# A change to a kernel

A Trainium2 kernel in raw Bass. Each change is traced through the code before it is run; then its result is given, and at the end why.

## The inputs

From the reference program:

~~~python
D_MODEL = 1024
BATCH = 1
SEQ = 256
DEPTH = 1
D_FF = 2816
F_GROUPS = 4
F_GROUP_CH = 128
F_WIDTH = F_GROUPS * F_GROUP_CH
DA_HEADS = 4
DA_HEAD_DIM = 64
DA_V_DIM = 2 * DA_HEAD_DIM
QK_WIDTH = DA_HEADS * 2 * DA_HEAD_DIM
V_WIDTH = DA_HEADS * DA_V_DIM
GATE_WIDTH = 2 * D_MODEL
IN_WIDTH = F_WIDTH + 2 * QK_WIDTH + V_WIDTH + GATE_WIDTH
REL_BUCKETS = 32
REL_MAX_DIST = 128
Q_BLOCK = 128
NORM_EPS = 1e-6
SUBLN_EPS = 1e-5
DEPTH_2 = 2
CHUNK = 64
N_A_LAYERS = DEPTH_2 // 2
N_B_LAYERS = DEPTH_2 - N_A_LAYERS
A_WIDTH = 2 * D_MODEL
A_GROUP_LEN = 128
A_HEAD_CH = 128
A_HEADS = A_WIDTH // A_HEAD_CH
B_HEAD_DIM = 64
B_HEADS = D_MODEL // B_HEAD_DIM
B_WIDTH = B_HEADS * B_HEAD_DIM
B_PREV_CHUNKS = 8
B_BAND = (B_PREV_CHUNKS + 1) * CHUNK
B_LEFT_PAD = B_PREV_CHUNKS * CHUNK
REL_CLIP = 256
N_REL = 2 * REL_CLIP + 1
EPS = 1e-6
NEG_INF = -1e30
_drawn_inputs = setup_inputs
def setup_inputs(seed=0):
    out = dict(first_inputs(seed))
    for name, value in second_inputs(seed + 1).items():
        if name != "x":
            out[name + "_2"] = value
    return out
def setup_inputs(seed=0):
    import zlib
    import numpy as np
    out = dict(_drawn_inputs(seed))
    spreads = {}
    factors = {'ffn1_norm': 4.879,
     'mix_norm': 2.947,
     'lambda_k1': 8.0,
     'lambda_q2': 8.0,
     'subln_g': 7.006,
     'ffn2_norm': 6.946,
     'a_norm_g_2': 3.753,
     'a_ln_g_2': 8.0,
     'a_ln_b_2': 8.0,
     'kv_norm_g_2': 8.0,
     'b_norm_g_2': 8.0,
     'final_norm_g_2': 2.843}
    for name, (base, spread) in spreads.items():
        noise = np.random.default_rng([zlib.crc32(name.encode()), seed]).standard_normal(out[name].shape)
        drawn = base * np.exp(spread * noise) if base else spread * noise
        out[name] = __import__('jax').numpy.asarray(drawn.astype(out[name].dtype))
    for name, factor in factors.items():
        out[name] = (out[name] * factor).astype(out[name].dtype)
    return out
~~~

## The kernel

This version passes the check below. Parts that the changes do not touch are left out, as marked.

~~~python
import itertools
from contextlib import ExitStack
import numpy as np
import concourse.bass as bass
from concourse import mybir
from concourse.alu_op_type import AluOpType as ALU
P = 128
TOK = 256
NT = TOK // P
D = 1024
KD = D // P
BC = 256
FF = 2816
NF = FF // BC
HEADS1, VDIM1, DH = 4, 128, 64
HEADS2 = 16
AW = 2048
CHUNK = 64
# ... lines 19 to 23 left out
BUCKETS = list(range(15, -1, -1)) + list(range(17, 32))
# ... lines 25 to 35 left out
for _i in range(NF):
    BLOCKS += [("ffn2", "gate", _i), ("ffn2", "up", _i)] + [("ffn2", "down", _i - 1)] * (_i > 0)
BLOCKS += [("ffn2", "down", NF - 1)]
# ... lines 39 to 45 left out
NTH = {b: n for n, b in enumerate(BLOCKS)}
# ... lines 47 to 50 left out
for _n, _b in enumerate(BLOCKS):
    _of_slot[_n % NRAW] += 32 if _b[1] == "yab" else 16
    LANDED.append(_of_slot[_n % NRAW])
H0 = {"ffn1": 0, "gates": 11, "ffn2": 15, "gmlp": 26, "chunk": 34}
ACT_B0 = {"gates": 0, "gmlp": 4}
PAIR0 = {"mixin": 1, "ffn2": 2, "vgate": 3, "chunk": 7, "chunk2": 8}
WIDE1 = range(2, 10)
WIDE = [("ffn1", k, i) for i in WIDE1 for k in ("gate", "up")] + [("ffn1", "gate", NF - 1)]
WIDE += [("mixin", k, 0) for k in ("q", "k", "uf")] + [("mixin", k, 1) for k in ("q", "k", "uf")]
WIDE += [("gates", k, i) for i in range(4) for k in ("ga", "gb")]
# ... lines 61 to 67 stand in the diff
RS_COL = {("norm", g, t): (32 + 2 * g + t, 1) for g in (0, 1) for t in range(NT)}
RS_COL |= {("head", 0): (74, 4), ("head", 1): (74, 4)}
RS_COL |= {("norm", 2, t): (36 + t, 1) for t in range(NT)}
RS_COL |= {(what, t): (c + t, 1) for t in range(NT) for what, c in (("first", 104), ("pair", 106))}
# ... lines 72 to 80 left out
SEMS = {
    "hi": "hi parts of weight blocks", "lo": "lo parts of weight blocks", "used": "weight blocks multiplied",
    "x_in00": "x of token tile 0 loaded, its first half", "x_in01": "its second half",
    "x_in10": "x of token tile 1 loaded, its first half", "x_in11": "its second half",
    "first0": "first half of weight block 0 loaded", "first1": "first half of weight block 1 loaded",
    "xf0": "x^T of token tile 0 times the first gain, first half", "xf1": "its second half",
    "xf2": "that of token tile 1, first half", "xf3": "its second half",
    "gc_ps": "first gain by features in a bank", "gc": "and in SBUF", "rb": "powers of the first norm along columns",
    "hi_first": "hi part of the first half of block 1",
    "const_in": "lambda vectors, subln gain and DFT matrices loaded",
    "gain0": "norm gains loaded into GAIN[0]", "gain1": "norm gains loaded into GAIN[1]",
    "ident": "identity (2 steps)", "half": "the exponent -1/2",
    "pair0": "pairs of blocks multiplied for token tile 0", "pair_silu": "first gate of the second layer, tile 0",
    "pair_h": "and its h",
    "acc_end": "banks of ACC that TensorE has ended (3 a phase; the last one, at the end its last half, counts in used)",
    "end_gain": "halves of the last gain in banks", "end_xg": "last norm: a half row of X times the gain",
    "end_row": "and times the power", "end_q": "quarters of the last half row", "end_var": "all but the last quarter row in its variance",
    "res": "half rows of X that took ACC", "ssq": "half rows squared", "var": "variances for GpSimd",
    "rsqrt": "powers by GpSimd", "xn": "half rows normalised", "xt_ps": "banks of transposed rows",
    "xt_hi": "their hi parts", "xt_lo": "their lo parts", "out_done": "output stored",
    "silu": "first gate (bank G) -> SA", "silu_first": "token tile 0 of the very first one", "h_first": "and of its h", "h_half": "first half of the last h of the first layer", "act_b": "second gate (bank U) -> SB", "h": "h in SBUF",
    "wide": "wide blocks half multiplied", "u_half": "last u block half multiplied", "wide_r": "right halves of their banks -> SBUF",
    "wide_sum": "left halves added to them (2 a block)",
    "last_u": "second gate, first half of the last block of a phase", "last_h": "its h", "last_hh": "hi part", "last_hl": "lo part",
    "f_h": "first half of the last h of the second layer", "f_hh": "its hi part", "f_hl": "its lo part",
    "a_ms": "mixed tokens times silu(z)",
    "g_half": "first half of the last attention branch", "g_o": "it gated", "g_h": "its h", "g_hh": "hi part", "g_hl": "lo part",
    "warm": "tables loaded ahead", "hh": "hi part of h", "hl": "lo part of h", "hT": "h of token-major blocks transposed",
    "yab_f": "Fourier half of a yab block multiplied", "gated_f": "Fourier branch gated", "gated_o": "attention branch gated",
    "bias_pos": "positions, bucket table and steps loaded", "bias_rel": "steps of bias_prepare",
    "bias_sign": "ScalarE's signs of key - query - step", "bias_prod": "its products of them with head 3's rises",
    "bias_dve": "VectorE's sums (3 heads a step)", "bias_acc": "GpSimd's additions for head 3",
    "bias_out": "heads 0 and 1 -> SBUF",
    "lam": "VectorE's steps of lambda", "lam_act": "exponentials of lambda",
    "m_q": "Q -> SBUF", "m_v": "V -> SBUF", "m_uf": "Fourier input -> SBUF",
    "m_s": "score banks", "m_add": "bias added", "m_max": "row maxima", "m_neg": "negated maxima",
    "m_exp": "exponentials", "m_rcp": "1 / row sums", "m_c2": "lambda / row sum", "m_t2": "second softmax scaled",
    "m_attn": "attention rows", "m_pT_ps": "attention transposed", "m_pT": "and in SBUF", "m_pv": "attention * V",
    "m_on": "o -> SBUF", "m_sq": "o squared", "m_ssq": "sums of o squared", "m_onn": "o normalised (4 a step)",
    "m_oT": "o transposed", "m_oT_hi": "its hi part", "m_oT_lo": "its lo part",
    "m_t1_ps": "half of the channel DFT", "m_t1a": "token tile 0 of all of it in SBUF (3)", "m_t1b": "token tile 1 (3)",
    "m_ft_ps": "half of the token DFT, cosine and sine part", "m_ft_cos": "all of the cosine part in SBUF (2)",
# ... lines 123 to 132 stand in the diff
    "b_neg": "negated maxima (2)", "b_exp": "exponentials (8)", "b_rcp": "1 / row sums", "b_p": "rows times them (2)",
    "b_pT_ps": "probabilities transposed (3)", "b_pTa": "banks G, U of them in SBUF (2)", "b_pTb": "bank R",
    "b_pv": "(probabilities * V)^T", "b_sz": "silu(z)",
}
def build(nc, T, out):
# ... lines 138 to 140 left out
    with ctx:
        KB = 1024
        cursor = [-(-nc.sbuf_base // 64) * 64]
        def at(name, cols, dt, offset):
            return nc.alloc_sbuf_tensor_at(name, [P, cols], dt, offset=offset)
# ... lines 146 to 149 left out
        def sb(name, cols, dt=f32):
            return at(name, cols, dt, region(4 * cols))
# ... lines 152 to 157 left out
        HH_LAST, HL_LAST = at("h_hi_last", 512, f32r, xn1), at("h_lo_last", 512, f32r, xn1 + 2 * KB)
# ... lines 159 to 164 left out
        OSQ = at("o_squared", 512, f32, cursor[0] - 2 * KB)
        IDENT = sb("ident", P)
        ST = sb("stats", 112)
        HALF = sb("minus_half", 4)
        r0 = region(16 * KB)
        XK_ALL = at("xTk", 2 * KD * TOK, f32r, r0)
        XK = [XK_ALL[:, c * KD * TOK:(c + 1) * KD * TOK] for c in range(2)]
        FT = [at("fourierT_hi", 4 * TOK, f32r, r0), at("fourierT_lo", 4 * TOK, f32r, r0 + 4 * KB)]
        OT = [at("attnT_hi", 4 * TOK, f32r, r0 + 8 * KB), at("attnT_lo", 4 * TOK, f32r, r0 + 12 * KB)]
        VG = at("v_gelu", NT * AW, f32, r0)
        a0 = region(44 * KB)
        B1 = at("bias1", HEADS1 * NT * TOK, f32, a0)
        QT1, KT1 = at("qT1", 512, f32, a0 + 8 * KB), at("kT1", 512, f32, a0 + 10 * KB)
        V1 = [at("v1a", 512, f32, a0 + 12 * KB), at("v1b", 512, f32, a0 + 14 * KB)]
        UF = at("ufT", 512, f32, a0 + 16 * KB)
        CC = at("dft_ch", 2 * NCH, f32, a0 + 18 * KB + 512)
        CS = at("dft_tok", NT * TOK, f32, a0 + 20 * KB)
        PT1 = [at("attnT_a", 512, f32, a0 + 23 * KB), at("attnT_b", 512, f32, a0 + 25 * KB)]
        SUBG = at("subln", VDIM1, f32, a0 + 27 * KB)
        LQ = at("lambda_in", 4 * DH, f32, a0 + 27 * KB + 512)
        REL = at("rel", NT * TOK, f32, a0 + 29 * KB)
        FTS = REL
        BTMP = at("bias_step", 2 * 512, f32, a0 + 31 * KB)
        PROD = [BTMP[:, b * 512:(b + 1) * 512] for b in range(2)]
        XTF, XTN = at("xT_first", NT * D, f32, r0 + 8 * KB), at("xT_normed", NT * D, f32, r0)
        SGN = [at(f"bias_sign{b}", 512, f32, r0 + b * 2 * KB) for b in range(4)]
        BASE = at("bias_base", HEADS1, f32, a0 + 43 * KB + 512)
        STAB = at("step_table", NSTEP * 5, f32, a0 + 39 * KB)
# ... lines 193 to 201 stand in the diff
        WG, WU = at("wide_gate", 512, f32, a0 + 20 * KB), at("wide_up", 512, f32, a0 + 22 * KB)
        HB = at("bias2", HEADS2 * TOK, f32, a0)
        PTB = at("probsT", 4 * 3 * P, f32, a0 + 16 * KB)
        V2 = [at(f"v2_{b}", 512, f32, a0 + (22 + 2 * b if b < 3 else 36) * KB) for b in range(4)]
        HH2 = [at(f"h_hi_c{b}", 512, f32r, a0 + (28 + 2 * b) * KB) for b in range(2)]
        HL2 = [at(f"h_lo_c{b}", 512, f32r, a0 + (32 + 2 * b) * KB) for b in range(2)]
        KT2, QT2 = SB, GAIN[0][:, 0:512]
        G, U, M, R = [ctx.enter_context(nc.psum_tensor(n, [P, 512], f32)) for n in ("pG", "pU", "pM", "pR")]
# ... lines 210 to 212 left out
        S = {n: ctx.enter_context(nc.semaphore("s_" + n)) for n in SEMS}
        full = [ctx.enter_context(nc.semaphore(f"s_full{s}")) for s in range(NRAW)]
        def v3(ap, a):
            return ap.rearrange("p (a c) -> p a c", a=a)
# ... lines 217 to 222 left out
        w_in, a_in, w_kv, w_qz = T["w_in"][0], T["a_w_in_2"][0], T["w_kv_2"], T["b_w_qz_2"][0]
        COLS = {("ffn1", "gate"): (T["ffn1_wg"][0], 0), ("ffn1", "up"): (T["ffn1_wu"][0], 0),
                ("ffn2", "gate"): (T["ffn2_wg"][0], 0), ("ffn2", "up"): (T["ffn2_wu"][0], 0),
# ... lines 226 to 230 left out
        ROWS = {("ffn1", "down"): T["ffn1_wd"][0], ("gates", "wout"): T["w_out"][0], ("ffn2", "down"): T["ffn2_wd"][0],
                ("gmlp", "aout"): T["a_w_out_2"][0], ("chunk", "bout"): T["b_w_out_2"][0]}
        def load_block(sp, n):
# ... lines 234 to 239 left out
            if kind == "yab":
                dst = v3(RAW[s][:, :], KD)
                sp.dma_start(dst[:, 0:4, :], cols_of(T["w_fourier_out"][0], i)).then_inc(full[s], 16)
                sp.dma_start(dst[:, 4:8, :], cols_of(T["w_attn_out"][0], i)).then_inc(full[s], 16)
# ... lines 244 to 249 left out
        def load_half(sp, n, half):
            w, j = COLS[BLOCKS[n][:2]]
            rows = slice(4 * half, 4 * half + 4)
            sp.dma_start(v3(RAW[n][:, :], KD)[:, rows, :], cols_of(w, j + BLOCKS[n][2])[:, rows, :]).then_inc(
                full[n] if half else S[f"first{n}"], 16)
        def hi_half(act, half):
            act.wait_ge(*((full[1], LANDED[1]) if half else (S["first1"], 16)))
            c = slice(half * KD * BC // 2, (half + 1) * KD * BC // 2)
            op = act.activation(HI[1][:, c], RAW[1][:, c], ACT.Copy)
# ... lines 259 to 268 left out
        def hi(act, n):
            if n < NB:
# ... lines 271 to 273 left out
                act.activation(HI[n % NHL][:, :], RAW[n % NRAW][:, :], ACT.Copy).then_inc(S["hi"], 1)
# ... lines 275 to 291 left out
        def load_x(engine, t, c):
            engine.dma_start(X[:, t * D + c * 512:t * D + (c + 1) * 512],
                             T["x"][0, t * P:(t + 1) * P, c * 512:(c + 1) * 512]).then_inc(S[f"x_in{t}{c}"], 16)
        def load_gain_first(engine):
            engine.dma_start(G8, T[GAINS[0]][0].rearrange("(k p) -> k p", p=P)).then_inc(S["gain0"], 16)
        def load_gain(sp, n):
# ... lines 298 to 301 left out
            sp.dma_start(GAIN[n % 2][:, :], w.partition_broadcast(P)).then_inc(S[f"gain{n % 2}"], 16)
        def to_features(pe, n, bank, x, k0=0, nk=KD, half_way=0, other=None, first_half=None, other_free=None):
# ... lines 304 to 319 left out
        def wide_to_features(pe, b, banks, free, x=None):
# ... lines 321 to 333 left out
        def summed(b, f):
            return S["wide_sum"], 2 * NTHW[b] + f + 1
        def to_tokens(pe, n, bank, x, tiles=range(NT), half_way=0, ks=range(KD)):
# ... lines 337 to 347 left out
        def pair_to_tokens(pe, n, bank, x, t, half_way=0, ks=range(KD)):
# ... lines 349 to 359 left out
        CONTRACT = {"ffn1": "down", "gates": "wout", "ffn2": "down", "gmlp": "aout", "chunk": "bout"}
        COUNT = {"ffn1": NF, "gates": 4, "ffn2": NF, "gmlp": 8, "chunk": 4}
# ... lines 362 to 365 left out
        def contract_part(pe, ph, i, t, halves=(0, 1), rs=range(2)):
# ... lines 367 to 369 left out
            for r in rs:
                hh, hl = (h[:, r * TOK + t * P:r * TOK + (t + 1) * P] for h in (xh, xl))
                for m, (a, w) in enumerate(((hh, wh), (hh, wl), (hl, wh))):
# ... lines 373 to 376 left out
        def contract_end(pe, half):
# ... lines 378 to 380 left out
            for r in range(2):
                hh, hl = (h[:, r * TOK + P:(r + 1) * TOK] for h in (xh, xl))
                for m, (a, w) in enumerate(((hh, wh), (hh, wl), (hl, wh))):
# ... lines 384 to 393 left out
        def contract_last(pe, ph, q=None):
# ... lines 395 to 397 left out
            contract_ready(pe, ph, b)
            contract_part(pe, ph, b, 0, (0,)).then_inc(S["acc_end"], 1)
# ... lines 400 to 407 stand in the diff
        def xt_bank(q, b):
            return (XBANK_B if q == 5 else XBANK_M if q in (1, 4) else XBANK)[b]
        def transposes(pe, q, t):
            g = q if q < 3 else q + 1
            for half in range(2):
                b = 2 * t + half
                pe.wait_ge(S["xn"], rows_done(g, t, half))
                for k in range(4):
                    c = t * D + (4 * half + k) * P
                    end = pe.transpose(xt_bank(q, b)[:, k * P:(k + 1) * P], XN[:, c:c + P], IDENT[:, :])
                end.then_inc(S["xt_ps"], 1)
        def busy(pe, n):
            for _ in range(n):
                pe.matmul(ACC[2][:, 0:P], IDENT[:, :], IDENT[:, :], start=True, stop=True)
# ... lines 422 to 426 left out
        def x_transposes(pe, t, half):
            b = 2 * t + half
            pe.wait_ge(S[f"x_in{t}{half}"], 16)
            for k in range(4):
                c = t * D + (4 * half + k) * P
                end = pe.transpose(XBANK[b][:, k * P:(k + 1) * P], X[:, c:c + P], IDENT[:, :])
            end.then_inc(S["xt_ps"], 1)
        def power_row(pe, t):
            c = RS_COL["norm", 0, t][0]
            pe.wait_ge(S["rsqrt"], RS_ORDER.index(("norm", 0, t)) + 1)
            pe.transpose(RB[t], ST[:, c:c + 1].broadcast_to([P, P]), IDENT[:, :]).then_inc(S["rb"], 1)
        def pe_start(pe):
# ... lines 439 to 441 left out
            pe.transpose(ACC[1][:, 0:KD], G8, IDENT[0:KD, 0:KD]).then_inc(S["gc_ps"], 1)
# ... lines 443 to 476 left out
        def pe_ffn(pe, ph, q, after=None):
# ... lines 478 to 637 left out
        def pe_gates(pe):
# ... lines 639 to 643 left out
            def branches(i, banks, free, other=None):
# ... lines 645 to 648 left out
                to_features(pe, n, banks[0], FT, 0, 4).then_inc(S["yab_f"], 1)
# ... lines 650 to 652 left out
                if other:
                    to_features(pe, n, banks[1], OT, 4, 4, other=other, first_half="g_half").then_inc(S["used"], 1)
                else:
                    to_features(pe, n, banks[1], OT, 4, 4).then_inc(S["used"], 1)
# ... lines 657 to 675 left out
            contract(pe, "gates", 1)
            wide("ga", 3, sums("gb", 2))
# ... lines 678 to 690 stand in the diff
            wh, wl = v3(HI[n % NHL][:, :], KD), v3(LO[n % NHL][:, :], KD)
            o = bank[:, place * BC:(place + 1) * BC]
# ... lines 693 to 698 left out
        def pe_gmlp(pe):
            n = NTH["vgate", "v", 0]
            pe.wait_ge(S["lo"], n + 2)
            pe.wait_ge(S["xt_lo"], 12 + 1)
            pair_to_tokens(pe, n, ACC[0], XT, 0, half_way=12 + 2).then_inc(S["pair0"], 1)
# ... lines 704 to 710 stand in the diff
            pair_to_tokens(pe, n, ACC[2], XT, 1, half_way=12 + 4).then_inc(S["used"], 2)
            pe.wait_ge(S["lo"], n + 4)
            one_to_tokens(pe, n + 3, ACC[1], 1, 0).then_inc(S["pair0"], 1)
            pair_to_tokens(pe, n + 2, ACC[3], XT, 1).then_inc(S["used"], 2)
            for m in (2, 3):
                pe.wait_ge(S["lo"], n + 2 * m + 2)
                pe.wait_ge(S["a_v"], 2 * (m - 2) + 1)
# ... lines 718 to 742 stand in the diff
                end.then_inc(S["a_mix"], 1)
            for i in range(2):
# ... lines 745 to 755 left out
            contract_part(pe, "gmlp", 0, 1).then_inc(S["used"], 1)
            for i in range(2, 8):
# ... lines 758 to 773 stand in the diff
                    mix(7, M)
                    pe.wait_ge(*summed(("gmlp", "u", 6), 0))
# ... lines 776 to 803 left out
        def b_pT(pe, i):
            for bank in PT_ORDER[i]:
                pe.wait_ge(S["b_p"], 2 * i + 1 + (bank is R))
                if bank is R:
                    for h in range(4):
                        end = pe.transpose(R[:, h * P:(h + 1) * P], XN[:, D + h * P:D + (h + 1) * P], IDENT[:, :])
                else:
                    for c in range(2):
                        h = c + 2 * (bank is U)
                        for kt in range(2):
                            end = pe.transpose(bank[:, (2 * c + kt) * P:(2 * c + kt + 1) * P],
                                               XN[:, h * TOK + kt * P:h * TOK + (kt + 1) * P], IDENT[:, :])
# ... lines 816 to 907 left out
        def power_first(pool, t):
            pool.wait_ge(S["var"], RS_ORDER.index(("first", t)) + 1)
            pool.tensor_tensor(ST[:, 104 + t:105 + t], ST[:, 38 + 2 * t:39 + 2 * t], HALF[:, 0:1],
                               ALU.pow).then_inc(S["rsqrt"], 1)
        def rows(dve, g, t, dst, rstd_of=None):
# ... lines 913 to 915 left out
            dve.wait_ge(S[f"gain{g % 2}"], 16 * (g // 2 + 1))
# ... lines 917 to 926 left out
        def xt_hi(act, q, x, b):
            act.wait_ge(S["xt_ps"], 4 * q + b + 1)
            act.activation(xt_dst(x[0], b), v3(xt_bank(q, b)[:, :], 4), ACT.Copy).then_inc(S["xt_hi"], 1)
# ... lines 930 to 945 left out
        def xt_hi_first(act, b):
            act.wait_ge(S["xn"], b + 1)
            act.activation(xt_dst(XT[0], b), normed(b), ACT.Copy).then_inc(S["xt_hi"], 1)
# ... lines 949 to 951 left out
        def h_hi(act, ph, i):
# ... lines 953 to 957 left out
            if ph in ("ffn1", "ffn2") and i == 0:
                act.wait_ge(S["hT"], 1 if ph == "ffn1" else 2)
                act.activation(HH[:, :], M[:, :], ACT.Copy).then_inc(S["hh"], 1)
# ... lines 961 to 964 left out
            act.activation(h_parts(ph, i)[0][:, :], H[:, :], ACT.Copy).then_inc(S["hh"], 1)
        LAST = D + 512
        def act_end(act):
            act.wait_ge(S["gain1"], 16 * 4)
            for c, bank in enumerate((G, U)):
                act.activation(bank[:, :], GAIN[1][:, c * 512:(c + 1) * 512], ACT.Copy).then_inc(S["end_gain"], 1)
# ... lines 971 to 982 left out
            act.activation(o, o, ACT.Copy, scale=ST[:, k:k + 1]).then_inc(S["end_row"], 1)
# ... lines 984 to 994 left out
        def wide_act(act, b, banks, dst, f, scale=1.0):
# ... lines 996 to 1001 left out
        def act_ffn2(act):
            for i in range(1, NF):
# ... lines 1004 to 1006 left out
                act.wait_ge(S["h"], H0["ffn2"] + i)
# ... lines 1008 to 1019 left out
            for half, (h, count, hh) in enumerate((("f_h", 1, "f_hh"), ("h", H0["ffn2"] + NF, "hh"))):
                c = slice(half * TOK, (half + 1) * TOK)
                act.wait_ge(S[h], count)
                act.activation(HH_LAST[:, c], H[:, c], ACT.Copy).then_inc(S[hh], 1)
# ... lines 1024 to 1041 left out
        def act_ffn(act, ph):
            for i in range(NF if ph == "ffn1" else 1):
# ... lines 1044 to 1052 left out
                if (ph, i) == ("ffn2", 0):
                    act.wait_ge(S["pair0"], PAIR0["ffn2"])
# ... lines 1055 to 1095 left out
        def t1_act(act, n):
            act.wait_ge(S["m_t1_ps"], n)
            for bank, dst, sem in ((M, SA, "m_t1a"), (R, SB, "m_t1b")):
                half = bank[:, 0:4 * NCH].rearrange("p (g c k) -> p g c k", g=2, c=2)
                full = dst[:, :].rearrange("p (g c k) -> p g c k", g=2, c=2)
                act.activation(full[:, :, :, 0:NCH], half, ACT.Copy).then_inc(S[sem], 1)
                for c, sign in enumerate((1.0, -1.0)):
                    act.activation(full[:, :, c, NCH:P], half[:, :, c, 63:0:-1], ACT.Copy, scale=sign).then_inc(S[sem], 1)
        def m_pT_act(act, j):
# ... lines 1105 to 1107 left out
            act.activation(PT1[0][:, :], ACC[0][:, :], ACT.Copy).then_inc(S["m_pT"], 1)
            act.wait_ge(S["m_pT_ps"], 2 * j + 2)
            act.activation(PT1[1][:, :], ACC[1][:, :], ACT.Copy).then_inc(S["m_pT"], 1)
# ... lines 1111 to 1114 left out
        def ft_cos_act(act, j):
# ... lines 1116 to 1120 left out
            act.activation(y[:, :, 0:NCOS], cos, ACT.Copy).then_inc(S["m_ft_cos"], 1)
            act.activation(y[:, :, NCOS:TOK], cos_back, ACT.Copy).then_inc(S["m_ft_cos"], 1)
        def ft_hi_act(act, j):
            act.wait_ge(S["m_ft"], 2 * j + 2)
            act.activation(FT[0][:, 2 * j * TOK:2 * (j + 1) * TOK], FTS[:, :], ACT.Copy).then_inc(S["m_ft_hi"], 1)
        def oT_act(act, j):
            act.wait_ge(S["m_oT"], j + 1)
            act.activation(OT[0][:, 2 * j * TOK:2 * (j + 1) * TOK], OTB[j][:, :], ACT.Copy).then_inc(S["m_oT_hi"], 1)
        def m_v_act(act, t):
# ... lines 1130 to 1133 left out
            act.activation(V1[t][:, :], (M, ACC[1])[t][:, :], ACT.Copy).then_inc(S["m_v"], 1)
# ... lines 1135 to 1169 left out
        def act_gates(act):
# ... lines 1171 to 1220 left out
            for half, (h, hh) in enumerate((("g_h", "g_hh"), ("h", "hh"))):
                c = slice(half * TOK, (half + 1) * TOK)
                act.wait_ge(S[h], H0["gates"] + 4 if half else 1)
                act.activation(HH_LAST[:, c], H[:, c], ACT.Copy).then_inc(S[hh], 1)
# ... lines 1225 to 1230 left out
        def act_pair(act, n):
# ... lines 1232 to 1238 left out
                act.wait_ge(S["res"], 8 + 2 * t + c + 1)
                square_to(m, X[:, half_row(t, c)], 12 + 2 * t + c)
# ... lines 1241 to 1257 stand in the diff
            square_xg(7, 1, 1)
            hi(act, n + 3)
            xt_hi(act, 3, XT, 2)
            xt_hi(act, 3, XT, 3)
        def act_gmlp(act):
# ... lines 1263 to 1273 left out
            def right(b, banks, dst):
                wide_act(act, b, banks, dst, 0)
                wide_act(act, b, banks, dst, 1)
# ... lines 1277 to 1322 left out
            act.activation(HH_LAST[:, 0:TOK], H[:, 0:TOK], ACT.Copy).then_inc(S["last_hh"], 1)
# ... lines 1324 to 1326 left out
            act.activation(HH_LAST[:, TOK:512], H[:, TOK:512], ACT.Copy).then_inc(S["hh"], 1)
        def act_chunk(act):
            n = NTH["chunk", "v", 0]
            def v(i):
# ... lines 1331 to 1334 left out
                act.activation(V2[i][:, :], (M, ACC[1])[i % 2][:, :], ACT.Copy).then_inc(S["b_v"], 1)
# ... lines 1336 to 1363 left out
            def p_t(i):
                if i:
                    act.wait_ge(S["b_pv"], i)
                for bank in PT_ORDER[i]:
                    if bank is not R:
                        two = slice(2, 4) if bank is U else slice(0, 2)
                        act.wait_ge(S["b_pT_ps"], pt_count(i, bank))
                        act.activation(v3(PTB[:, :], 4)[:, two, P:3 * P], v3(bank[:, :], 2),
                                       ACT.Copy).then_inc(S["b_pTa"], 1)
# ... lines 1373 to 1488 left out
        def bias_prepare(dve):
# ... lines 1490 to 1519 left out
            first, final = BUCKETS[0] * h4, BUCKETS[-1] * h4
# ... lines 1521 to 1534 left out
        def bias_sign(act, s):
# ... lines 1536 to 1547 left out
            else:
                if s > 2:
                    act.wait_ge(S["bias_acc"], s - 2)
                act.activation(PROD[s % 2], SGN[s % 4][:, :], ACT.Copy, scale=rise).then_inc(S["bias_prod"], 1)
        def bias_out(act):
            act.wait_ge(S["bias_dve"], 3 * NSTEP)
            for h, bank in enumerate((M, R)):
                act.activation(B1_OF[:, :, h, :], v3(bank[:, :], NT), ACT.Copy).then_inc(S["bias_out"], 1)
# ... lines 1556 to 1589 left out
        def wide_dve(dve, b, banks, dst, f):
            dve.wait_ge(S["wide_r"], 2 * NTHW[b] + f + 1)
            o = dst[:, f * TOK:(f + 1) * TOK]
            dve.tensor_tensor(o, banks[f][:, 0:TOK], o, ALU.add).then_inc(S["wide_sum"], 1)
# ... lines 1594 to 1598 left out
        def dve_ffn2(dve):
            def h_last(up):
                first, second = slice(0, TOK), slice(TOK, 512)
                dve.wait_ge(S["silu"], H0["ffn2"] + NF)
                wide_dve(dve, up, (M, R), WU, 0)
                dve.wait_ge(*summed(up, 0))
                dve.tensor_tensor(H[:, first], WU[:, first], SA[:, first], ALU.mult).then_inc(S["f_h"], 1)
# ... lines 1606 to 1611 left out
                dve.wait_ge(S["hh"], H0["ffn2"] + NF)
                dve.tensor_tensor(HL_LAST[:, second], H[:, second], HH_LAST[:, second].bitcast(f32),
                                  ALU.subtract).then_inc(S["hl"], 1)
            for i in range(1, NF):
# ... lines 1616 to 1624 left out
                dve.wait_ge(S["hl"], H0["ffn2"] + i)
# ... lines 1626 to 1631 left out
                dve.wait_ge(S["silu"], H0["ffn2"] + i + 1)
# ... lines 1633 to 1807 left out
        def dve_gates(dve):
# ... lines 1809 to 1820 left out
            def gated_last():
                first, second = slice(0, TOK), slice(TOK, 512)
# ... lines 1823 to 1827 left out
                dve.tensor_tensor(SB[:, first], R[:, first], SB[:, first], ALU.mult).then_inc(S["g_o"], 1)
# ... lines 1829 to 1831 left out
                dve.tensor_tensor(H[:, first], SA[:, first], SB[:, first], ALU.add).then_inc(S["g_h"], 1)
# ... lines 1833 to 1878 left out
        def dve_pair(dve, n):
# ... lines 1880 to 1884 left out
            def variances(t):
# ... lines 1886 to 1889 left out
                dve.wait_ge(S["var"], RS_ORDER.index(("first", t)) + 1)
# ... lines 1891 to 1918 left out
            dve.wait_ge(S["used"], NTH["ffn2", "down", NF - 1] + 1)
# ... lines 1920 to 1931 left out
            for t in range(NT):
                dve.wait_ge(S["rsqrt"], RS_ORDER.index(("first", t)) + 1)
# ... lines 1934 to 1938 left out
        def dve_gmlp(dve):
# ... lines 1940 to 1944 left out
            def v_ln(i):
                if i > 1:
                    dve.wait_ge(S["a_mix"], i - 1)
                dve.wait_ge(S[f"a_par{i % 2}"], 16 * (i // 2 + 1))
                par, x = APAR[i % 2], VL[i % 2]
                for t in range(NT):
                    dve.scalar_tensor_tensor(out=x[:, t * BC:(t + 1) * BC], in0=v3(VG[:, :], NT)[:, t, i * BC:(i + 1) * BC],
                                             scalar=ST[:, 70 + t:71 + t], in1=par[:, 0:BC], op0=ALU.add,
                                             op1=ALU.mult).then_inc(S["a_vg"], 1)
                if i == 0:
                    dve.wait_ge(S["rsqrt"], RS_ORDER.index(("ln",)) + 1)
                for t in range(NT):
                    dve.wait_ge(S["a_vg"], 2 * i + t + 1)
# ... lines 1958 to 1971 stand in the diff
                b_s = v3(APAR[i % 2][:, 2 * BC:3 * BC], 2).unsqueeze(2).broadcast_to([P, 2, NT, P])
                if i:
                    dve.wait_ge(S["h"], H0["gmlp"] + i)
                dve.tensor_tensor(x4, m4, b_s, ALU.add).then_inc(S["a_zu"], 1)
                dve.wait_ge(S["a_zu"], i + 1)
# ... lines 1977 to 2006 left out
                dve.bn_aggr(ST[:, 96 + 2 * t:98 + 2 * t], BST[:, t * 24:(t + 1) * 24]).then_inc(S["a_mv"], 1)
            dve.wait_ge(S["a_mv"], 2)
# ... lines 2009 to 2017 stand in the diff
                for f in range(2):
                    wide_dve(dve, ("gmlp", "z", i), (G, R), WG, f)
# ... lines 2020 to 2042 left out
            for i in range(2, 8):
# ... lines 2044 to 2051 left out
                    gated_last()
                    break
                wide_dve(dve, u, (U, M), WU, 0)
# ... lines 2055 to 2061 stand in the diff
        def b_softmax(dve, i):
            if i:
                dve.wait_ge(S["b_pT_ps"], 3 * i)
            hb = HB[:, i * 4 * TOK:(i + 1) * 4 * TOK].rearrange("p (h k) -> p h k", h=4)
            for n, bank in enumerate((G, U)):
# ... lines 2067 to 2096 left out
        def dve_chunk(dve):
# ... lines 2098 to 2107 left out
            dve.memset(v3(HB[:, :], HEADS2)[0:CHUNK, :, 0:CHUNK], NEG).then_inc(S["b_mask"], 1)
# ... lines 2109 to 2165 left out
        def pool_bias(pool):
            for s in range(1, NSTEP):
                pool.wait_ge(S["bias_prod"], s + 1)
                pool.wait_ge(S["lo"], AFTER_LO[s])
                if s > 1:
                    pool.wait_ge(S["bias_acc"], s - 1)
# ... lines 2172 to 2184 stand in the diff
        def store_quarter(engine, q):
            rows_out = out[0].rearrange("(t p) (n c) -> t n p c", p=P, n=4)
            engine.dma_start(rows_out[1, 2 + q], XN[:, LAST + q * BC:LAST + (q + 1) * BC]).then_inc(S["out_done"], 16)
        block = ctx.enter_context(nc.Block())
        @block.sync
        def _(sp):
# ... lines 2191 to 2198 left out
            sp.dma_start(POS[:, 0:TOK], T["positions"][0].partition_broadcast(P),
                         allow_slow_non_contiguous=True).then_inc(S["bias_pos"], 16)
            sp.dma_start(POS[:, 3 * TOK:3 * TOK + NT], T["positions"][0].rearrange("(t p) -> p t", p=P),
                         allow_slow_non_contiguous=True).then_inc(S["bias_pos"], 16)
            sp.dma_start(RBI[:, :], T["rel_bias"].rearrange("b h -> (b h)").partition_broadcast(P),
                         allow_slow_non_contiguous=True).then_inc(S["bias_pos"], 16)
            sp.dma_start(STAB[:, 4 * NSTEP:5 * NSTEP], T["steps"].partition_broadcast(P),
                         allow_slow_non_contiguous=True).then_inc(S["bias_pos"], 16)
            load_block(sp, 3)
            for n in range(LEAD + 1, NB):
                b = BLOCKS[n - LEAD]
                if b == ("ffn1", "gate", 3):
                    load_gain(sp, 1)
                    for m, name in enumerate(("lambda_q1", "lambda_k1", "lambda_q2", "lambda_k2")):
                        sp.dma_start(LQ[:, m * DH:(m + 1) * DH], T[name][0].partition_broadcast(P)).then_inc(S["const_in"], 16)
                    sp.dma_start(SUBG[:, :], T["subln_g"][0].partition_broadcast(P)).then_inc(S["const_in"], 16)
                    sp.dma_start(CC[:, :], T["dft_ch"]).then_inc(S["const_in"], 16)
                    sp.dma_start(v3(CS[:, :], NT), T["dft_tok"]).then_inc(S["const_in"], 16)
                elif b == ("gates", "ga", 0):
                    load_gain(sp, 2)
                elif b == ("ffn2", "gate", 0):
                    load_gain(sp, 3)
                elif b == ("ffn2", "gate", 1):
# ... lines 2222 to 2236 left out
        def _(pool):
            pool.memset(IDENT[:, :], 0.0).then_inc(S["ident"], 1)
            pool.memset(HALF[:, :], -0.5).then_inc(S["half"], 1)
            pool.wait_ge(S["ident"], 1)
            pool.affine_select(out=IDENT[:, :], in_=IDENT[:, :], compare_op=ALU.not_equal, fill=1.0, base=0,
                               pattern=[[-1, P]], channel_multiplier=1).then_inc(S["ident"], 1)
            pool.wait_ge(S["half"], 1)
            power(pool, ("norm", 0, 0))
            power(pool, ("norm", 0, 1))
# ... lines 2246 to 2267 stand in the diff
            src = bass.AP(T["b_rel_bias_2"].tensor, P + 1, [[1, P], [NREL2, HEADS2], [1, TOK]])
            pool.dma_start(v3(HB[:, :], HEADS2), src).then_inc(S["b_hb"], 16)
            power(pool, ("norm", 7, 0))
# ... lines 2271 to 2275 left out
        def _(act):
# ... lines 2277 to 2296 left out
            act_turn(act, 1, 2, 2, XT, NTH["ffn2", "gate", 0])
            act_ffn(act, "ffn2")
# ... lines 2299 to 2305 left out
        def _(dve):
# ... lines 2307 to 2329 left out
            dve_ffn(dve, "ffn2")
# ... lines 2331 to 2336 left out
        def _(pe):
# ... lines 2338 to 2341 left out
            pe_ffn(pe, "ffn2", 2, 3)
            pe_gmlp(pe)
            pe_chunk(pe)
def kernel(**inputs):
    import concourse.bacc as bacc
    from concourse.bass_utils import run_bass_kernel_spmd
    arrays = {name: np.ascontiguousarray(a) for name, a in inputs.items()}
    ch, tk = np.arange(P), np.arange(TOK)
    ang_c = 2 * np.pi * (np.outer(ch, ch) % P) / P
    ang_t = 2 * np.pi * (np.outer(tk, tk) % TOK) / TOK
    cos, sin = np.cos(ang_c)[:, :NCH], np.sin(ang_c)[:, :NCH]
    arrays["dft_ch"] = (np.concatenate([cos, sin], 1) / np.sqrt(P * TOK)).astype(np.float32)
    dft = np.concatenate([np.cos(ang_t)[:, :NCOS], -np.sin(ang_t)[:, 1:NSIN + 1]], 1).reshape(NT, P, TOK)
    arrays["dft_tok"] = np.ascontiguousarray(dft.transpose(1, 0, 2)).astype(np.float32)
# ... lines 2356 to 2361 stand in the diff
    out = nc.dram_tensor("out", (1, TOK, D), mybir.dt.float32, kind="ExternalOutput").ap()
    build(nc, T, out)
    r = run_bass_kernel_spmd(nc, [{"in_" + name: a for name, a in arrays.items()}], core_ids=[0])
    return r.results[0]["out"]
~~~

## The check

Each version is built for the chip and then run in the instruction-level simulator with its race detector on. The run must end, and the outputs must be finite and agree with the reference within bounds. A version can fail by a data race, a semaphore race, a deadlock, NaN or inf, wrong values, a read of memory that it has not written, or a refusal by the build. The simulator fills memory that was never written with NaN and refuses most reads of bytes that still belong to an earlier tile. The race detector takes semaphore waits and drains, with what follows from them, as order. Queue order serves between TensorE's matmuls and transposes, except in the row-tile case below; on another engine it does not order a compute instruction's write after an earlier compute instruction's read, whatever the distance. It also counts as data races, when nothing orders them, two engines on one PSUM bank and 32-partition quadrant, reads included; two matmuls from different row tiles of one tiling mode into one bank and quadrant; and two Pool instructions in which different Q7 cores both read or both write the same 16 partitions, the cores being counted from each operand's start partition. A wait on an engine's compute instruction covers its earlier compute instructions. Most reads of SBUF or PSUM bytes last written under another tensor's name are refused, padding included.

## Change 1, to the kernel above

~~~diff
--- before.py
+++ after.py
@@ -61,7 +61,6 @@
 WIDE += [("ffn2", k, i) for i in range(1, NF) for k in ("gate", "up")]
 WIDE += [("gmlp", k, i) for i in range(0, 7) for k in ("z", "u")] + [("gmlp", "z", 7)]
 WIDE += [b for b in BLOCKS if b[0] == "chunk" and b[1] in ("k", "q", "z")]
-EARLY = 4
 NTHW = {b: n for n, b in enumerate(WIDE)}
 UNITS = [(0, 0), (0, 1), (1, 0), (1, 1), (2, 0), (2, 1), (4, 0), (4, 1), (3, 0), (3, 1),
          (5, 0), (5, 1), (6, 0), (6, 1), (7, 0), (7, 1)]
@@ -123,10 +122,9 @@
     "m_ft": "sine part added (2)", "m_ft_hi": "hi part of the DFT", "m_ft_lo": "its lo part",
     "a_xg": "half rows of X times the final norm's gain", "a_pair": "steps of the two norms' variances",
     "a_v": "v after gelu", "a_bn": "its statistics by 256", "a_mv": "its mean and variance (a token tile each)",
-    "a_mu": "its negated mean", "a_zero": "W_s^T masked part",
-    "a_par0": "LayerNorm parameters loaded, even blocks", "a_par1": "odd blocks", "a_ws": "W_s loaded", "a_wt_ps": "W_s transposed",
-    "a_wt": "and in SBUF (2 parts)", "e_ws": "W_s of the first eight heads loaded", "e_ps": "transposed (2 banks)",
-    "e_wt": "and in SBUF (2)", "e_zero": "their masked part", "a_vg": "(v - mean) * gain (2 tiles)", "a_vs": "v after LayerNorm (2 tiles)",
+    "a_mu": "its negated mean",
+    "a_par0": "LayerNorm parameters loaded, even blocks", "a_par1": "odd blocks", "a_ws": "W_s^T of all heads loaded",
+    "a_zero": "its masked part", "a_vg": "(v - mean) * gain (2 tiles)", "a_vs": "v after LayerNorm (2 tiles)",
     "a_mix": "tokens mixed", "a_zu": "b_s added",
     "b_hb": "relative bias loaded", "b_mask": "chunk mask in it", "b_k": "K -> SBUF", "b_q": "Q -> SBUF",
     "b_v": "V -> SBUF", "b_s": "score banks (4 an iteration)", "b_add": "bias added (3)", "b_max": "row maxima (2)",
@@ -193,9 +191,7 @@
         RBI = at("rel_bias", 32 * HEADS1, f32, a0 + 39 * KB + 704)
         POS = at("positions", 3 * TOK + 8, i32, a0 + 40 * KB + 256)
         APAR = [at(f"ln_slices{b}", 3 * BC, f32, a0 + 3 * b * KB) for b in range(2)]
-        WS = at("ws", 2 * P, f32, a0 + 6 * KB)
-        WT = at("wsT", 2 * P, f32, a0 + 7 * KB)
-        WS_E, WT_E = at("ws_early", EARLY * 2 * P, f32, a0 + 24 * KB), at("wsT_early", EARLY * 2 * P, f32, a0 + 28 * KB)
+        WT = at("wsT", HEADS2 * P, f32, a0 + 24 * KB)
         VL = [at(f"v_ln{b}", 512, f32, a0 + 8 * KB + 2 * b * KB) for b in range(2)]
         MX = at("mixed", 512, f32, a0 + 12 * KB)
         BST = at("v_stats", NT * 4 * 6, f32, a0 + 14 * KB)
@@ -400,8 +396,6 @@
             contract_part(pe, ph, b, 0, (1,)).then_inc(S["acc_end"], 1)
             contract_part(pe, ph, a, 1).then_inc(S["used"], 1)
             contract_part(pe, ph, b, 1, (0,)).then_inc(S["acc_end"], 1)
-            if q == 3:
-                w_s_early(pe)
             if q is not None:
                 transposes(pe, q, 0)
             contract_part(pe, ph, b, 1, (1,)).then_inc(S["used"], 1)
@@ -678,13 +672,6 @@
             wide("gb", 3, [h(3)] * 2)
             branches(3, (M, R), sums("ga", 3) + [sums("gb", 3)[0]], G)
             contract_last(pe, "gates", 2)
-        def w_s_early(pe):
-            pe.wait_ge(S["h"], H0["ffn2"] + NF)
-            pe.wait_ge(S["e_ws"], 16)
-            for b, bank in enumerate((M, R)):
-                for h in range(4):
-                    end = pe.transpose(bank[:, h * P:(h + 1) * P], WS_E[:, (4 * b + h) * P:(4 * b + h + 1) * P], IDENT[:, :])
-                end.then_inc(S["e_ps"], 1)
         UB = ((U, ACC[0]), (U, ACC[2]))
         VGB = ((ACC[0], ACC[2]), (ACC[1], ACC[3]))
         def one_to_tokens(pe, n, bank, place, t, ks=range(KD)):
@@ -704,7 +691,7 @@
             pe.wait_ge(S["lo"], n + 3)
             pe.wait_ge(S["res"], 12)
             one_to_tokens(pe, n + 2, ACC[1], 0, 0, range(0, 4))
-            pe.wait_ge(S["e_wt"], 2)
+            pe.wait_ge(S["h"], H0["ffn2"] + NF)
             transposes(pe, 3, 1)
             one_to_tokens(pe, n + 2, ACC[1], 0, 0, range(4, KD))
             pe.wait_ge(S["xt_lo"], 12 + 3)
@@ -718,25 +705,14 @@
                 pair_to_tokens(pe, n + 2 * m, VGB[m % 2][0], XT, 0).then_inc(S["pair0"], 1)
                 pe.wait_ge(S["a_v"], 2 * (m - 2) + 2)
                 pair_to_tokens(pe, n + 2 * m, VGB[m % 2][1], XT, 1).then_inc(S["used"], 2)
-            def w_s_transposed(i):
-                if i < EARLY:
-                    return
-                pe.wait_ge(S["a_ws"], 16 * (i - EARLY + 1))
-                pe.wait_ge(S["a_wt"], 2 * (i - EARLY))
-                for h in range(2):
-                    end = pe.transpose(R[:, h * P:(h + 1) * P], WS[:, h * P:(h + 1) * P], IDENT[:, :])
-                end.then_inc(S["a_wt_ps"], 1)
             def mix(i, bank):
                 pe.wait_ge(S["a_vs"], 2 * (i + 1))
-                if i < EARLY:
-                    pe.wait_ge(S["e_wt"], 2)
-                    pe.wait_ge(S["e_zero"], 1)
-                else:
-                    pe.wait_ge(S["a_wt"], 2 * (i - EARLY + 1))
                 if i:
                     pe.wait_ge(S["a_zu"], i)
+                else:
+                    pe.wait_ge(S["a_zero"], 1)
                 for h in range(2):
-                    w = WT_E[:, (2 * i + h) * P:(2 * i + h + 1) * P] if i < EARLY else WT[:, h * P:(h + 1) * P]
+                    w = WT[:, (2 * i + h) * P:(2 * i + h + 1) * P]
                     for g in range(NT):
                         end = pe.matmul(bank[:, h * TOK + g * P:h * TOK + (g + 1) * P],
                                         VL[i % 2][:, g * BC + h * P:g * BC + (h + 1) * P], w, start=True, stop=True)
@@ -758,16 +734,13 @@
                 z, u = ("gmlp", "z", i), ("gmlp", "u", i)
                 pe.wait_ge(S["lo"], NTH[z] + 1)
                 wide_to_features(pe, z, (G, R), (summed(("gmlp", "z", 1), 0) if i == 2 else (S["a_zu"], i),
-                                                 summed(("gmlp", "z", i - 1), 1) if i <= EARLY - 1 else
-                                                 (S["a_wt"], 2 * (i - EARLY + 1))))
+                                                 summed(("gmlp", "z", i - 1), 1)))
                 pe.wait_ge(S["lo"], NTH[u] + 1)
                 if i < 7:
                     wide_to_features(pe, u, (U, M), (summed(("gmlp", "u", 1), 0), (S["a_zu"], 2)) if i == 2 else
                                      [summed(("gmlp", "u", i - 1), f) for f in range(2)])
                     pe.wait_ge(*summed(z, 0))
                     mix(i, G)
-                    pe.wait_ge(*summed(z, 1))
-                    w_s_transposed(i + 1)
                     contract(pe, "gmlp", i - 1)
                 else:
                     pe.wait_ge(*summed(("gmlp", "u", 6), 1))
@@ -1241,17 +1214,12 @@
             def square_xg(m, t, c):
                 act.wait_ge(S["a_xg"], 2 * t + c + 1)
                 square_to(m, XN[:, half_row(t, c)], 16 + 2 * t + c)
-            def w_s_out(b):
-                act.wait_ge(S["e_ps"], b + 1)
-                act.activation(WT_E[:, b * 512:(b + 1) * 512], (M, R)[b][:, :], ACT.Copy).then_inc(S["e_wt"], 1)
             for c in range(2):
                 square_x(2 * c, 0, c)
                 square_xg(2 * c + 1, 0, c)
             hi(act, n + 2)
-            w_s_out(0)
             xt_hi(act, 3, XT, 0)
             xt_hi(act, 3, XT, 1)
-            w_s_out(1)
             square_x(4, 1, 0)
             square_x(5, 1, 1)
             square_xg(6, 1, 0)
@@ -1958,14 +1926,6 @@
                     o = x[:, t * BC:(t + 1) * BC]
                     dve.scalar_tensor_tensor(out=o, in0=o, scalar=ST[:, 72 + t:73 + t], in1=par[:, BC:2 * BC],
                                              op0=ALU.mult, op1=ALU.add).then_inc(S["a_vs"], 1)
-            def w_s(i):
-                if i < EARLY:
-                    return
-                dve.wait_ge(S["a_mix"], i)
-                dve.wait_ge(S["a_wt_ps"], i - EARLY + 1)
-                r3, w3 = v3(R[:, 0:2 * P], 2), v3(WT[:, :], 2)
-                dve.tensor_copy(w3[0:CHUNK, :, :], r3[0:CHUNK, :, :]).then_inc(S["a_wt"], 1)
-                dve.tensor_copy(w3[CHUNK:P, :, CHUNK:P], r3[CHUNK:P, :, CHUNK:P]).then_inc(S["a_wt"], 1)
             def mixed(i, bank):
                 dve.wait_ge(S["a_mix"], i + 1)
                 m4, x4 = (v[:, :].rearrange("p (h g t) -> p h g t", h=2, g=NT) for v in (bank, MX))
@@ -2009,9 +1969,6 @@
             mv = v3(ST[:, 96:100], NT)
             dve.tensor_scalar(ST[:, 72:74], mv[:, :, 1], 1e-6, None, ALU.add).then_inc(S["var"], 1)
             dve.tensor_scalar(ST[:, 70:72], mv[:, :, 0], -1.0, None, ALU.mult).then_inc(S["a_mu"], 1)
-            dve.memset(v3(WT[:, :], 2)[CHUNK:P, :, 0:CHUNK], 0.0).then_inc(S["a_zero"], 1)
-            dve.wait_ge(S["e_wt"], 2)
-            dve.memset(v3(WT_E[:, :], 2 * EARLY)[CHUNK:P, :, 0:CHUNK], 0.0).then_inc(S["e_zero"], 1)
             dve.wait_ge(S["a_mu"], 1)
             v_ln(0)
             def z_sums(i):
@@ -2055,7 +2012,6 @@
                 wide_dve(dve, u, (U, M), WU, 1)
                 mixed(i, G)
                 gated(i)
-                w_s(i + 1)
                 v_ln(i + 1)
                 lo(dve, n + 5)
                 h_lo(dve, "gmlp", i)
@@ -2172,13 +2128,12 @@
                 pool.tensor_tensor(B1_OF[:, :, 3, :], B1_OF[:, :, 3, :], v3(PROD[s % 2], NT), ALU.add).then_inc(S["bias_acc"], 1)
         def load_ln_params(pool, i):
             pool.dma_start(APAR[i % 2][:, :], T["a_par"][i, :].partition_broadcast(P)).then_inc(S[f"a_par{i % 2}"], 16)
-        def load_w_s_early(pool):
+        def load_w_s(pool):
             pool.wait_ge(S["lo"], NTH["ffn2", "gate", 2] + 1)
-            ws = T["a_w_s_2"][0].rearrange("h t s -> t h s")
-            pool.dma_start(v3(WS_E[:, :], 2 * EARLY), ws[:, 0:2 * EARLY, :]).then_inc(S["e_ws"], 16)
-        def load_w_s(pool, i):
-            ws = T["a_w_s_2"][0].rearrange("(n h) t s -> t n h s", h=2)
-            pool.dma_start(v3(WS[:, :], 2), ws[:, i, :, :]).then_inc(S["a_ws"], 16)
+            pool.dma_start(WT[:, :], T["a_ws_t"]).then_inc(S["a_ws"], 16)
+            pool.wait_ge(S["a_ws"], 16)
+            pool.memset(v3(WT[:, :], HEADS2)[CHUNK:P, :, 0:CHUNK], 0.0).then_inc(S["a_zero"], 1)
+            pool.wait_ge(S["a_zero"], 1)
         def store(engine, t, c):
             rows_out = out[0].rearrange("(t p) (n c) -> t n p c", p=P, n=2)
             engine.dma_start(rows_out[t, c], XN[:, half_row(t, c)]).then_inc(S["out_done"], 16)
@@ -2246,22 +2201,17 @@
             pool_bias(pool)
             for what in RS_ORDER[2:RS_ORDER.index(("first", 0))]:
                 power(pool, what)
-            load_w_s_early(pool)
+            load_w_s(pool)
             for t in range(NT):
                 power_first(pool, t)
                 power(pool, ("pair", t))
             pool.wait_ge(S["res"], 12)
             load_ln_params(pool, 0)
             load_ln_params(pool, 1)
-            load_w_s(pool, EARLY)
             power(pool, ("ln",))
-            for i in range(7):
-                if i >= EARLY:
-                    pool.wait_ge(S["a_wt_ps"], i - EARLY + 1)
-                    load_w_s(pool, i + 1)
-                if i < 6:
-                    pool.wait_ge(S["a_zu"], i + 1)
-                    load_ln_params(pool, i + 2)
+            for i in range(6):
+                pool.wait_ge(S["a_zu"], i + 1)
+                load_ln_params(pool, i + 2)
             power(pool, ("norm", 5, 0))
             power(pool, ("norm", 5, 1))
             pool.wait_ge(S["res"], 16)
@@ -2356,6 +2306,7 @@
     arrays["steps"] = 0.5 - np.array(STEPS, np.float32)
     parts = [arrays.pop(name).reshape(AW // BC, BC) for name in ("a_ln_g_2", "a_ln_b_2", "a_b_s_2")]
     arrays["a_par"] = np.concatenate(parts, axis=1)
+    arrays["a_ws_t"] = np.ascontiguousarray(arrays.pop("a_w_s_2")[0].transpose(2, 0, 1)).reshape(P, HEADS2 * P)
     nc = bacc.Bacc("TRN2", target_bir_lowering=False, num_devices=1)
     T = {name: nc.dram_tensor("in_" + name, a.shape, mybir.dt.from_np(a.dtype), kind="ExternalInput").ap()
          for name, a in arrays.items()}
~~~

### Trace

1. The diff, in order.
- `EARLY` is removed.
- `SEMS`: `a_wt_ps`, `a_wt`, `e_ws`, `e_ps`, `e_wt`, `e_zero` go; `a_ws` and `a_zero` change meaning.
- `WS`, `WS_E`, `WT_E` and the small `WT` go; the new `WT` has 2048 fp32 columns at `a0 + 24 * KB`.
- `contract_last` and `w_s_early`: the TensorE transposes into M and R go, with waits on `h` and `e_ws`.
- `pe_gmlp`: the wait `e_wt >= 2` before `transposes(pe, 3, 1)` becomes `h >= H0["ffn2"] + NF`.
- `w_s_transposed` goes; `mix` waits `a_zero >= 1` at i = 0 and reads `WT` at head `2 * i + h`.
- z loop: R's free condition is always `summed(("gmlp", "z", i - 1), 1)`; the wait `summed(z, 1)` goes.
- `act_pair`: `w_s_out` goes.
- `dve_gmlp`: `w_s`, two memsets and the `e_wt` wait go.
- GpSimd: `load_w_s` does one DMA, a wait, a memset and a wait; the loop loads only `APAR`.
- Host: new array `a_ws_t`.

2. Layout and values. `load_w_s_early` shows `a_w_s_2[0]` read as `h t s`. `transpose(2, 0, 1)` gives (s, h, t), reshaped to [128, 2048], so partition s, column `h * 128 + t`. The old TensorE transpose of a [t, s] block gave the same layout. The memset `[CHUNK:P, :, 0:CHUNK]` zeroes s ≥ 64, t < 64, as the old one did. `mix(0)` reads columns 0–127 and 128–255; `mix(3)` 768–1023; `mix(7)` 1792–2047, the last column. All in bounds, and the values match.

3. Bytes of `WT`: a0+24 KB to a0+32 KB, which `WS_E` (24–28) and `WT_E` (28–32) covered. The DMA now also writes 28–32 KB at the early point `lo >= NTH["ffn2", "gate", 2] + 1`. Who held those bytes? `PT1[1]` (25–27), `SUBG`, `LQ`, `REL`/`FTS` (29–31) and the first KB of `BTMP` (31–32), all in the first layer's mixing and bias. Their results feed `FT`, `OT` and `B1`; TensorE reads `FT` and `OT` before ffn2, and the `lo` of an ffn2 block needs a weight slot TensorE has released. `PROD` is read by GpSimd itself in `pool_bias`, whose sums attention consumes. `WG`, `WU` end at 24 KB. The order follows from semaphores.

4. Later owners: `V2[1]`, `V2[2]` (24–28 KB) and `HH2` (28–32 KB) in the chunk phase. `WT` is now read until `mix(7)`; those writers copy results of later TensorE work, and matmuls complete in program order. The DMA writes every byte under the name `wsT` before any read.

5. GpSimd sequence. `pool.wait_ge(S["a_ws"], 16)` orders the memset after the only DMA on `a_ws`. `a_zero` has one increment, waited at 1 by GpSimd and by `mix(0)`; later `mix` calls follow on the TensorE queue. The memset spans partitions 64–127, while `power` works from partition 0; the pair would count as different Q7 cores, but `pool.wait_ge(S["a_zero"], 1)` stands before `power_first`, and the wait on `lo` plus the DMA wait precede it. A memset into SBUF starting at partition 64 is legal for GpSimd. No wait depends on later work, so there is no cycle.

6. Removed `w_s_early` carried `h >= 26` (15 + 11) on TensorE before `transposes(pe, 3, 0)`. `xt_bank(3, b)` is `XBANK[b]`, whose definition is left out. Is VectorE's read of M and R in `h_last` still ordered before the tile-0 transposes? `contract_part(pe, ph, b, ...)` of the last down block precedes them after `contract_ready`, and needs both halves of `HH_LAST`, of which ScalarE writes the second after its wait for `h` at `H0["ffn2"] + NF`. The last `h` is thus covered through the contraction.

7. The replaced wait before `transposes(pe, 3, 1)`. `e_wt >= 2` meant ScalarE had emptied M and R of W_s, which suggests banks b = 2, 3 are M and R. It also came after `xt_hi(act, 3, XT, 0)` and `(…, 1)` in ScalarE's order. With W_s gone, the last readers of M and R are ffn2's last up block: `wide_act` on the right halves, `wide_dve(dve, up, (M, R), WU, 0)` on M's left half and the same call with 1 on R's. `wide_dve` waits on `wide_r`, and the last `h` follows both sums. `h >= 26` closes this. Banks b = 0, 1 are other banks, so the lost order after their `xt_hi` matters only if they alias b = 2, 3; four distinct b per q speak against that.

8. R in the z loop. The sequence per trip, for i < 7: z into (G, R), u into (U, M), `mix(i, G)`, contraction.
- i = 2, 3: the condition is unchanged, `summed(z1, 1)` and `summed(z2, 1)`.
- i = 4: before, `a_wt >= 2`, VectorE's copy out of R. Now `summed(z3, 1)`, count `2 * NTHW + 2`: VectorE's read of R's left half, after ScalarE's read of its right half through `wide_r`.
- i = 7: `summed(z6, 1)`, same form.
In the printed lines, R has no other reader in these trips: `gated` multiplies SBUF values, and `mixed(i, G)` reads G. VectorE's sums of z come before the `a_zu` of that trip, so the count is reachable. Removing `pe.wait_ge(*summed(z, 1))` moves that wait to the next trip's write of R; `contract` writes only the ACC banks.

9. Removed `w_s(i + 1)` on VectorE carried `a_mix >= i + 1`, already waited in `mixed(i, G)`. `v_ln(i + 1)` keeps `dve.wait_ge(S["a_mix"], i - 1)` for `VL`. In the old code `w_s(7)` ordered R's use before anything after trip 7; R then holds z7, whose sums precede the last `h`, so `pe_chunk` gains no new exposure. The removed `dve.wait_ge(S["e_wt"], 2)` guarded only the `WT_E` memset; VectorE has already consumed `a_v`, which ScalarE signals later than `w_s_out` stood.

10. GpSimd loop: trips 0–5 wait `a_zu >= i + 1` and load `APAR[i % 2]`, parameters 2–7, unchanged. The lost waits on `a_wt_ps` guarded only `WS`. `power(pool, ("norm", 5, 0))` has its own `var` wait. One neighbour remains: the `HB` load at a0..a0+16 KB overlays `APAR`, `VL`, `MX`, and it follows `pool.wait_ge(S["res"], 16)`, the end of gmlp.

11. Space and build: no region grows, since `WT` sits inside the 44 KB at a0; six semaphores fewer. The DMA is contiguous, 8 KB per partition, fp32 to fp32. `a_w_s_2` is popped and no printed line still uses `T["a_w_s_2"]`.

12. Weighing. No step reached a fault. The riskiest new accesses are the write of R at i ≥ 4, closed by `summed(("gmlp", "z", i - 1), 1)`, and `transposes(pe, 3, 1)`, closed by `pe.wait_ge(S["h"], H0["ffn2"] + NF)`. The early DMA over 28–32 KB rests on a chain partly in lines left out, the remaining possible race. The forecast is a pass.

Verdict before the run: it passes the check (chance of passing: 77 in 100).

### Result

The version passed the check. It also gave the right result on a Trainium2 chip.

## Why change 1 passed

A near version failed with a data race:

~~~text
RaceCondition: Serialization hazard (Pool instruction with Q7 core 0 writing SBUF partitions 64-79 then Pool instruction with Q7 core 4 writing SBUF partitions 64-79): the earlier instruction is Pool instruction #47 and engine Pool is only synchronized with Pool instructions through #45 when the current instruction issues; two Q7 cores both reading, or both writing, the same 16 SBUF partitions at the same time can corrupt data and hang the Pool engine (seen on trn2 hardware). Make the Pool engine wait for the earlier instruction's completion before it issues the current one.
Earlier instruction:
[cut]
~~~

From that version to this one:

~~~diff
--- before.py
+++ after.py
@@ -2134,4 +2134,5 @@
             pool.wait_ge(S["a_ws"], 16)
             pool.memset(v3(WT[:, :], HEADS2)[CHUNK:P, :, 0:CHUNK], 0.0).then_inc(S["a_zero"], 1)
+            pool.wait_ge(S["a_zero"], 1)
         def store(engine, t, c):
             rows_out = out[0].rearrange("(t p) (n c) -> t n p c", p=P, n=2)
~~~

The place most open to a fault was the new memset in `load_w_s`: `pool.memset(v3(WT[:, :], HEADS2)[CHUNK:P, :, 0:CHUNK], 0.0)` starts at partition 64. The rule comes from the check and the message: Q7 cores are counted from each operand's start partition, so core 0 writes partitions 64-79 there. A Pool instruction whose output starts at partition 0 gives those partitions to core 4 (64 / 16). The next such instruction is the `tensor_tensor` of `power_first`, which writes `ST[:, 104 + t:105 + t]` and waits only on `var`, a count that says nothing of the memset. The message names #47 as the earlier instruction, and its text is cut there. Among the printed Pool instructions only the memset writes from partition 64, and the one line that repairs the run waits for it, so it is the earlier instruction; by the order of the code, `power_first` is the later one.

`pool.wait_ge(S["a_zero"], 1)` closes it; the near version lacks only this line. The passing kernel had both `W_s^T` memsets on VectorE, so the pair did not exist.

The Trainium skill, "GPSIMD Engine Reference", agrees that consecutive Pool instructions are no barrier between cores. On trn2 this has been seen to corrupt data and hang the engine, as the message says; the near version was not run on a chip.

The trace in hindsight. The forecast was right. Step 5 decided it: it saw that the memset and the power "would count as different Q7 cores" and closed that with `pool.wait_ge(S["a_zero"], 1)`, the line the near version lacks. Step 12 left it out of the riskiest accesses.

The "six semaphores fewer" of step 11 is right: `a_ws` and `a_zero` stay, and the six names that step 1 lists go. Step 3's list of earlier owners is short by one: `PT1[0]`, at 23 to 25 KB, also lies under the first KB of `WT`; it belongs to the same first-layer attention, so the argument is the same. Step 9 misplaces `w_s(7)`: the old code ran it in trip 6, as `w_s(i + 1)`, and it ordered R before the write of z in trip 7, which step 8 covers with `summed(z6, 1)`.

Steps 3, 6, 7 and 8 rested on left-out lines (`lo`, `contract_ready`, `XBANK`, `gated`); step 7 guessed that banks 2 and 3 are M and R. The pass settles that the early DMA into `WT` and the rewrites of R are ordered for the detector.

To carry over. When an instruction is added to GpSimd with an operand that starts at a partition other than its neighbours' start, check that a wait that covers it, or an explicit drain, stands between it and the next Pool instruction in which a different Q7 core reads, or writes, the same 16 partitions as it does, even in another tensor, and likewise between it and the last such instruction before it.
